# A change to a kernel

A Trainium2 kernel in Tile. Each change is traced through the code before it is run; then its result is given, and at the end why.

## The inputs

From the reference program:

~~~python
D_MODEL = 1024
BATCH = 1
SEQ = 512
DEPTH = 4
CHUNK = 64
N_MIXERS = 3
EPS = 1e-6
N_FOX = (DEPTH + 2) // 3
N_S5 = (DEPTH + 1) // 3
N_POOL = DEPTH // 3
FOX_HEADS = 16
FOX_HEAD_DIM = D_MODEL // FOX_HEADS
Q_BLOCK = 128
FOX_IN = 3 * D_MODEL + FOX_HEADS
FORGET_BIAS_CENTER = 3.0
S5_GROUP = 16
S5_GROUPS = D_MODEL // S5_GROUP
S5_STATE = 64
S5_DT_MIN = 1e-3
S5_DT_MAX = 1e-1
POOL_WINDOWS = (2, 4, 8, 16)
POOL_GROUPS = len(POOL_WINDOWS)
POOL_WIDTH = D_MODEL // POOL_GROUPS
D_FF = -(-8 * D_MODEL // (3 * 256)) * 256
F32 = jnp.float32
DEPTH_2 = 2
MLA_HEADS = 8
QK_NOPE_DIM = 64
QK_ROPE_DIM = 32
V_HEAD_DIM = 64
Q_LORA_RANK = 256
KV_LORA_RANK = 128
QK_HEAD_DIM = QK_NOPE_DIM + QK_ROPE_DIM
D_ATTN = MLA_HEADS * V_HEAD_DIM
ROPE_THETA = 10000.0
SSD_HEADS = 8
SSD_HEAD_DIM = 64
SSD_GROUPS = 2
SSD_STATE = 128
CONV_WIDTH = 4
CHUNK_2 = 128
D_SSD = SSD_HEADS * SSD_HEAD_DIM
D_CONV = D_SSD + 2 * SSD_GROUPS * SSD_STATE
D_MIX = D_ATTN + D_SSD
N_MOD = 6
def setup_inputs(seed=0):
    out = dict(first_inputs(seed))
    for name, value in second_inputs(seed + 1).items():
        if name != "x":
            out[name + "_2"] = value
    return out
def setup_inputs(seed=0):
    import zlib
    import numpy as np
    out = dict(_drawn_inputs(seed))
    spreads = {}
    factors = {'s5_a_re': 8.0,
     'pool_b': 8.0,
     'norm2_w_2': 2.722,
     'b_ada_2': 3.353,
     'q_a_norm_w_2': 8.0,
     'kv_a_norm_w_2': 8.0,
     'q_nope_norm_w_2': 8.0,
     'q_pe_norm_w_2': 8.0,
     'k_nope_norm_w_2': 8.0,
     'k_pe_norm_w_2': 8.0,
     'conv_b_2': 8.0,
     'd_skip_2': 3.04,
     'ssd_norm_w_2': 3.938}
    for name, (base, spread) in spreads.items():
        noise = np.random.default_rng([zlib.crc32(name.encode()), seed]).standard_normal(out[name].shape)
        drawn = base * np.exp(spread * noise) if base else spread * noise
        out[name] = __import__('jax').numpy.asarray(drawn.astype(out[name].dtype))
    for name, factor in factors.items():
        out[name] = (out[name] * factor).astype(out[name].dtype)
    return out
~~~

## The kernel

This version passes the check below. Parts that the changes do not touch are left out, as marked.

~~~python
from collections import deque
from contextlib import ExitStack
import numpy as np
import concourse.bass as bass
import concourse.tile as tile
from concourse import mybir
from concourse._compat import with_exitstack
F32 = mybir.dt.float32
F32R = mybir.dt.float32r
BF16 = mybir.dt.bfloat16
I32 = mybir.dt.int32
AF = mybir.ActivationFunctionType
ALU = mybir.AluOpType
AX = mybir.AxisListType
PSUM = bass.MemoryType.PSUM
DRAM = bass.MemoryType.DRAM
P = 128
S = 512
D = 1024
# ... lines 20 to 22 left out
NB = 4
# ... lines 24 to 26 left out
CH = 1024
# ... lines 28 to 30 left out
NJ = 64
NPAIR = 32
# ... lines 33 to 57 left out
):
    nc = tc.nc
    v, a, g_, pe, sp = nc.vector, nc.scalar, nc.gpsimd, nc.tensor, nc.sync
    cp = ctx.enter_context(tc.tile_pool(name="const", bufs=1))
# ... lines 62 to 64 left out
    ps = ctx.enter_context(tc.tile_pool(name="ps", bufs=1, space=PSUM))
    dr = ctx.enter_context(tc.tile_pool(name="dr", bufs=1, space=DRAM))
    def acc(name="acc"):
        return ps.tile([P, S], F32, name=name, tag="acc", bufs=4)
    def scp(name="sc"):
        return ps.tile([P, S], F32, name=name, tag="sc", bufs=2)
    def tpp(name="tp"):
        return ps.tile([P, S], F32, name=name, tag="tp", bufs=1)
    def pvp(name="pv"):
        return ps.tile([P, S], F32, name=name, tag="pv", bufs=1)
# ... lines 75 to 117 left out
    def wnext(n, *ks):
        s0 = st["slot"]
# ... lines 120 to 125 left out
        sl = slice(o * P, (o + n) * P)
# ... lines 127 to 131 left out
    def mm(o, l, r, s0, s1):
        pe.matmul(o, lhsT=l, rhs=r, start=s0, stop=s1)
# ... lines 134 to 142 left out
    def ts(out_, in_, s1, op0, s2=None, op1=None, eng=None):
        (eng or v).tensor_scalar(out=out_, in0=in_, scalar1=s1, scalar2=s2, op0=op0, **({"op1": op1} if op1 else {}))
    def stt(out_, in0, sc_, in1, op0, op1):
        v.scalar_tensor_tensor(out=out_, in0=in0, scalar=sc_, in1=in1, op0=op0, op1=op1)
    def tt(out_, in0, in1, op, eng=None):
        (eng or v).tensor_tensor(out=out_, in0=in0, in1=in1, op=op)
# ... lines 149 to 157 left out
        for c_ in (720, 120, 24, 6, 2, 1):
# ... lines 159 to 166 left out
        for p_ in PI2:
# ... lines 168 to 176 left out
    bg = deque()
# ... lines 178 to 181 left out
    def with_bg(th):
        out_ = []
# ... lines 184 to 196 left out
        for s_ in due[len(main)]:
# ... lines 198 to 212 left out
    def xk(k, sl=slice(None)):
        return X["h", k][:, sl], X["l", k][:, sl]
    def ntile(name, bufs=1, shape=(P, S), dtype=F32):
        return np_.tile(list(shape), dtype, name=name, tag=name, bufs=bufs)
# ... lines 217 to 229 left out
    def split_scaled(m, gcol, perm):
        src = x[:, m, :]
        h, l = new_X(m)
        hf = h.bitcast(F32)
        if perm:
            src, h, l, hf = perm_in(src), perm_out(h), perm_out(l), perm_out(hf)
        a.activation(h, src, AF.Copy, scale=gcol)
        v.scalar_tensor_tensor(out=l, in0=src, scalar=gcol, in1=hf, op0=ALU.mult, op1=ALU.subtract)
    def make_rstd(sq, perm=False, name="rstd", n=D):
        p_ = acc("nps")
        mm(p_, ones, sq, True, True)
        s_ = ntile("std")
        a.activation(s_, p_, AF.Sqrt, bias=epsc, scale=1.0 / n)
# ... lines 243 to 250 left out
    def ffn(name_gu, name_dn, lay, deferred, post):
        with tc.tile_pool(name="ffn", bufs=1, reuse_waits="tile") as fp:
            ph = fp.tile([P, KF, S], F32R, name="ph")
            pl = fp.tile([P, KF, S], F32R, name="pl")
            r = None
            for f in range(KF):
                pg, pu = acc("pg"), acc("pu")
                for t, c0 in ((pg, f * P), (pu, DFF + f * P)):
                    for k in range(KD):
                        w = wnext(1, ("t", name_gu, lay, k * P, c0))
                        p3(t, w, xk(k), k == 0, k == KD - 1)
                    if deferred and r is None:
                        r = make_rstd(nrm["sq"])
                t1 = fp.tile([P, S], F32, name="t1", tag="t1", bufs=2)
                t2 = fp.tile([P, S], F32, name="t2", tag="t2", bufs=2)
                if deferred:
                    v.tensor_tensor(out=t1, in0=pg, in1=r, op=ALU.mult)
                    a.activation(t1, t1, AF.Silu)
                    v.tensor_tensor(out=t2, in0=pu, in1=t1, op=ALU.mult)
                    g_.tensor_tensor(out=t2, in0=t2, in1=r, op=ALU.mult)
                else:
                    a.activation(t1, pg, AF.Silu)
                    v.tensor_tensor(out=t2, in0=pu, in1=t1, op=ALU.mult)
                a.activation(ph[:, f, :], t2, AF.Copy)
                v.tensor_tensor(out=pl[:, f, :], in0=t2, in1=ph[:, f, :].bitcast(F32), op=ALU.subtract)
                bgstep(3)
            for m in range(KD):
                po = acc("po")
                for f in range(KF):
                    w = wnext(1, ("t", name_dn, lay, f * P, m * P))
                    p3(po, w, (ph[:, f, :], pl[:, f, :]), f == 0, f == KF - 1)
                post(m, po)
                bgstep(3)
    def add_x(m, p_):
        v.tensor_tensor(out=x[:, m, :], in0=x[:, m, :], in1=p_, op=ALU.add)
    def attn_pair(pool, scores_of, c_of, v_of, OT, hp):
        units = [(hh, i) for i in range(NB) for hh in range(2)]
        stt = {}
        thunks = []
        def scores(u):
            hh, i = units[u]
            s_ = scp()
# ... lines 293 to 298 left out
            c_ = c_of(hh)
            if c_ is None:
                v.tensor_reduce(out=nm, in_=s_[:, :w], axis=AX.X, op=ALU.min)
                src = s_
            else:
                v.tensor_tensor_reduce(out=pr[:, :w], in0=s_[:, :w], in1=c_[:, :w], scale=1.0, scalar=3e38,
                                       op0=ALU.add, op1=ALU.min, accum_out=nm)
                src = pr
# ... lines 307 to 309 left out
        def trans(u):
# ... lines 311 to 316 left out
            pt = pool.tile([P, S], F32, name="pt", tag="pt", bufs=2)
# ... lines 318 to 324 left out
        def pv(u):
            hh, i = units[u]
            pt, rs = stt.pop(u)
            if u == 0:
                stt["o"] = pool.tile([P, NB, P], F32, name="ob", tag="ob", bufs=1)
# ... lines 330 to 343 left out
        for s_ in range(n + 2):
# ... lines 345 to 352 left out
    def out_steps(name, lay, rhs, post, open_=4, ktail=1):
        out_ = []
# ... lines 355 to 363 left out
        for m0 in range(0, KD, open_):
            for m in range(m0, m0 + open_):
                for k in range(KD - ktail):
                    out_.append(lambda m=m, k=k: step(m, range(k, k + 1)))
            for m in range(m0, m0 + open_):
                out_.append(lambda m=m: step(m, range(KD - ktail, KD)))
        return out_
    c_d = [dr.tile([16, S], F32, name=f"c_d{i}") for i in range(2)]
    def fox(lay, post):
        with tc.tile_pool(name="fox", bufs=1, reuse_waits="tile") as fp:
# ... lines 374 to 380 left out
            for k in range(KD):
                sl = slice(k * 16, k * 16 + 16)
                p3(pf[:16, :], (w[0][:, sl], w[1][:, sl]), xk(k), k == 0, k == KD - 1)
            walign(4)
            r = make_rstd(nrm["sq"])
            pc = acc("pc")
            for b in range(NB):
                mm(pc[:, b:b + 1], nrm["sq"][:, b * P:(b + 1) * P], ones[:, 0:1], True, True)
            rc = fp.tile([P, NB], F32, name="rc")
            a.activation(rc, pc[:, :NB], AF.Sqrt, bias=epsc, scale=1.0 / D)
            v.reciprocal(rc, rc)
            f, y, t, z = (
                fp.tile([P, S], F32, name=n_, tag=g0, bufs=2)[:16, :]
                for n_, g0 in (("f", "pr"), ("y", "pr"), ("t", "pt"), ("z", "pt"))
            )
            tt(f, pf[:16, :], r[:16, :], ALU.mult)
            ts(f, f, col("fox_b", lay)[:16], ALU.add)
            ts(y, f, -1.0, ALU.mult)
# ... lines 399 to 401 left out
            stt(y, f, 0.0, z, ALU.min, ALU.subtract)
            v.tensor_tensor_scan(z, ones[:16, 0:1].to_broadcast([16, S]), y, 0.0, ALU.mult, ALU.add)
            sp.dma_start(c_d[lay], z)
            for half in range(2):
                pss = [acc("pV") for _ in range(NB)]
                for k in range(KD):
                    w = wnext(4, *[("t", "fox_w_in", lay, k * P, 2 * D + half * 512 + c * P) for c in range(4)])
                    for b in range(NB):
                        p3(pss[b], xk(k, slice(b * P, (b + 1) * P)), w, k == 0, k == KD - 1)
                    bgstep()
                for b in range(NB):
                    a.activation(V[:, b, half * 512:half * 512 + 512], pss[b], AF.Copy, scale=rc[:, b:b + 1])
            HD = {}
            def proj(hp):
                out_ = []
                lo, hi = slice(0, 64), slice(64, P)
                def rt(name, n_=4):
                    return fp.tile([P, S], F32R, name=name, tag=name, bufs=n_)
                def load_c():
                    for hh in range(2):
                        t_ = fp.tile([P, S], F32, name="cbc", tag="cbc", bufs=3)
                        sp.dma_start(t_, c_d[lay][2 * hp + hh, :].partition_broadcast(P))
                        HD["c", hp, hh] = t_
                def qfin(p_):
                    t_ = fp.tile([P, S], F32, name="tq", tag="tq", bufs=1)
                    stt(t_, p_, -0.125, r, ALU.mult, ALU.mult)
                    for hh, own, oth in ((0, lo, hi), (1, hi, lo)):
                        q = rt("QA")
                        a.activation(q[own], t_[own], AF.Copy)
                        tt(q[oth], t_[own], q[own].bitcast(F32), ALU.subtract)
                        HD["q", hp, hh] = q
                def kfin(p_):
# ... lines 434 to 436 left out
                    for hh, own, oth in ((0, lo, hi), (1, hi, lo)):
                        ka = rt("KA")
                        a.activation(ka[own], t_[own], AF.Copy)
                        a.activation(ka[oth], t_[own], AF.Copy)
                        tt(kb[own], t_[own], ka[own].bitcast(F32), ALU.subtract)
                        HD["k", hp, hh] = ka
                    HD["kb", hp] = kb
                for which, fin in ((0, qfin), (1, kfin)):
                    hold = {}
                    def step(k, which=which, fin=fin, hold=hold):
                        if k == 0:
                            hold["p"] = acc("pq")
                            if which == 0:
                                load_c()
                        w = wnext(1, ("t", "fox_w_in", lay, k * P, which * D + hp * P))
# ... lines 452 to 454 left out
                    out_ += [lambda k=k, step=step: step(k) for k in range(KD)]
                return out_
            def attn(hp):
                def sc_(hh, o, ql, w):
                    w = max(w, 256)
                    own = slice(64, P) if hh else slice(0, 64)
                    q = HD["q", hp, hh]
                    mm(o[:, :w], q[:, ql], HD["k", hp, hh][:, :w], True, False)
                    mm(o[:, :w], q[own, ql], HD["kb", hp][own, :w], False, False)
# ... lines 464 to 467 left out
                main += with_bg(proj(hp))
            n_ = len(main) // KD
            lag = n_ // 4
            main += out_steps("fox_w_out", lay, lambda k: OT[k], post, ktail=2)
            mix_at(main, [(attn(hp), n_ * (hp + 1) + lag, n_ * (hp + 2) + (lag if hp < KD - 1 else 24 - n_))
                          for hp in range(KD)])
    def log1p(y, t, z):
        v.tensor_scalar(out=t, in0=y, scalar1=2.0, scalar2=None, op0=ALU.add)
        v.reciprocal(t, t)
        v.tensor_tensor(out=z, in0=y, in1=t, op=ALU.mult)
        v.tensor_tensor(out=y, in0=z, in1=z, op=ALU.mult)
        v.tensor_scalar(out=t, in0=y, scalar1=2.0 / 15, scalar2=None, op0=ALU.mult)
        for n in (13, 11, 9, 7, 5, 3):
            v.scalar_tensor_tensor(out=t, in0=t, scalar=2.0 / n, in1=y, op0=ALU.add, op1=ALU.mult)
        v.scalar_tensor_tensor(out=z, in0=t, scalar=2.0, in1=z, op0=ALU.add, op1=ALU.mult)
# ... lines 483 to 494 stand in the diff
            return bp.tile(list(shape), dtype, name="s5" + name, tag="s5" + name, bufs=bufs)
        def start():
            pr = mk("par", shape=(P, 3, NPAIR))
            sp.dma_start(pr, s5p)
            z_ = mk("z", shape=(16, P))
            g_.memset(z_, 0.0)
            for q in range(4):
                sp.dma_start(kp_d[q * 16:(q + 1) * 16, :, 0:P].rearrange("g c n -> c g n"),
                             z_.unsqueeze(1).to_broadcast([16, 16, P]))
            T["par"] = pr
            for nm in ("pr", "pi", "prn"):
                T[nm] = mk(nm, shape=(P, NPAIR, 9))
        def poles():
            pr = T["par"]
            are, aim, ldt = pr[:, 0, :], pr[:, 1, :], pr[:, 2, :]
            dt_, er, th = mk("dt"), mk("e"), mk("th")
# ... lines 511 to 520 stand in the diff
            v.memset(T["pr"][:, :, 0], 1.0)
            v.memset(T["pi"][:, :, 0], 0.0)
# ... lines 523 to 534 stand in the diff
            nr, ni = mk("nr"), T["pi"][:, :, 1]
            den, t_ = mk("den"), mk("t")
            cr, ci = mk("cr"), mk("ci")
            ts(nr, T["pr"][:, :, 1], -1.0, ALU.add)
            tt(den, are, are, ALU.mult)
            tt(t_, aim, aim, ALU.mult)
            tt(den, den, t_, ALU.add)
            v.reciprocal(den, den)
            tt(cr, nr, are, ALU.mult)
            tt(t_, ni, aim, ALU.mult)
            tt(cr, cr, t_, ALU.add)
            tt(cr, cr, den, ALU.mult)
            tt(ci, ni, are, ALU.mult)
            tt(t_, nr, aim, ALU.mult)
            tt(ci, ci, t_, ALU.subtract)
            tt(ci, ci, den, ALU.mult)
            T["cr"], T["ci"] = cr, ci
        def powers():
            r_, i_, t_ = T["pr"], T["pi"], mk("t")
            for n_ in range(2, 9):
                tt(r_[:, :, n_], r_[:, :, n_ - 1], r_[:, :, 1], ALU.mult)
                tt(t_, i_[:, :, n_ - 1], i_[:, :, 1], ALU.mult)
                tt(r_[:, :, n_], r_[:, :, n_], t_, ALU.subtract)
                tt(i_[:, :, n_], r_[:, :, n_ - 1], i_[:, :, 1], ALU.mult)
# ... lines 559 to 587 stand in the diff
            H = {}
            ps_ = slice(NB2 * q, NB2 * q + NB2)
            def load():
                H["bc"] = mk("bc", shape=(P, NB2, 4, 16), bufs=2)
                sp.dma_start(H["bc"], s5bc[:, ps_])
            def bbar():
                bc = H["bc"]
                sh = [P, NB2, 16]
                br, bi = bc[:, :, 0, :], bc[:, :, 1, :]
                cr = T["cr"][:, ps_].unsqueeze(2).to_broadcast(sh)
                ci = T["ci"][:, ps_].unsqueeze(2).to_broadcast(sh)
                o, t_ = mk("bb", shape=(P, 2, NB2, 16)), mk("t1", shape=tuple(sh))
                tt(o[:, 0], cr, br, ALU.mult)
                tt(t_, ci, bi, ALU.mult)
                tt(o[:, 0], o[:, 0], t_, ALU.subtract)
                tt(o[:, 1], cr, bi, ALU.mult)
                tt(t_, ci, br, ALU.mult)
                tt(o[:, 1], o[:, 1], t_, ALU.add)
                blk = mk("blk", shape=(P, 2, NB2, 32))
# ... lines 607 to 610 left out
            def wide(name, n_, pw, sgn, xr, xi, eng):
                sh = [P, NB2, n_, 16]
                o = [mk(name + str(i), shape=tuple(sh), bufs=1 if name == "bl" else 2) for i in range(2)]
                t_ = mk("tw" if eng is v else "twg", shape=tuple(sh))
                b4 = lambda ap: ap.unsqueeze(3).to_broadcast(sh)
                x4 = lambda ap: ap.unsqueeze(2).to_broadcast(sh)
                p_r, p_i, p_rn = (b4(T[k_][:, ps_, pw]) for k_ in ("pr", "pi", "prn"))
                tt(o[0], p_r, x4(xr), ALU.mult, eng)
                tt(t_, p_i, x4(xi), ALU.mult, eng)
                tt(o[0], o[0], t_, ALU.subtract, eng)
                tt(o[1], p_rn if sgn < 0 else p_r, x4(xi), ALU.mult, eng)
                tt(t_, p_i, x4(xr), ALU.mult, eng)
                tt(o[1], o[1], t_, ALU.subtract if sgn < 0 else ALU.add, eng)
                return o
            def bl():
                H["bl"] = wide("bl", 8, slice(7, None, -1), 1, H["bb"][:, 0], H["bb"][:, 1], v)
# ... lines 627 to 633 stand in the diff
                    for ri in range(2):
# ... lines 635 to 642 stand in the diff
                    for ri in range(2):
                        mm(p_[0:32, i * P:(i + 1) * P], H["blk"][:, ri, i, :],
                           H["cp"][ri][:, i, 0:8, :].rearrange("p t c -> p (t c)"), ri == 0, ri == 1)
                ev = mk("evk", shape=(32, NB2, P))
                a.activation(ev.rearrange("p i n -> p (i n)"), p_[0:32, :NB2 * P], AF.Copy)
                for par in range(2):
                    sp.dma_start(
                        kp_d[4 * q:4 * q + 4, :, P:2 * P].rearrange("(i two) c n -> two c i n", two=2)[par],
                        ev[par * 16:par * 16 + 16])
            return load, bbar, bl, cpow, mats, kmat
        def toep(Q):
            for s_ in range(8):
                sp.dma_start(tp_d[Q, s_ * 16:(s_ + 1) * 16],
                             kp_d[16 * Q:16 * Q + 16, :, P - 16 * s_:2 * P - 16 * s_].rearrange("g c n -> c g n"))
        blocks = [block(q) for q in range(16)]
        out_.append(blocks[0][0])
        for q in range(17):
            if q + 1 < 16:
                out_.append(blocks[q + 1][0])
            if q < 16:
                out_ += blocks[q][1:4]
            if q:
# ... lines 665 to 676 stand in the diff
            u = [ft(f"u{m}", (P, S)) for m in range(KD)]
# ... lines 678 to 755 stand in the diff
                    sp.dma_start(ym, y_d[8 * m:8 * m + 8].rearrange("g c t j -> (g c) (t j)"))
                    stt(ym, u[m], col("s5_d", m), ym, ALU.mult, ALU.add)
                    a.activation(ym, ym, AF.Gelu_apprx_tanh)
                    gh, gl = new_X(m)
                    a.activation(gh, ym, AF.Copy)
                    tt(gl, ym, gh.bitcast(F32), ALU.subtract)
            r = None
            for m in range(KD):
                p_ = acc("pu5")
                for k in range(KD):
                    w = wnext(1, ("t", "s5_w_in", lay, k * P, m * P))
                    p3(p_, w, xk(k), k == 0, k == KD - 1)
                if r is None:
# ... lines 769 to 788 stand in the diff
            for ks in ((0, 1, 2, 3), (4, 5), (6, 7)):
                if ks[0] == 4:
                    gelu(2)
                    ymat(3)
                if ks[0] == 6:
                    gelu(3)
                for m in range(first):
                    for which in range(2):
                        if ks[0] == 0:
                            hold[m, which] = acc("pgl") if len(hold) < 4 else scp("pgl")
                        for k in ks:
                            w = wnext(1, ("t", "s5_w_glu", lay, k * P, which * D + m * P))
                            p3(hold[m, which], w, xk(k), k == 0, k == KD - 1)
            def glu(m, pv_, pg):
                sg = ft("sg", (P, S), 2)
                a.activation(sg, pg, AF.Sigmoid)
# ... lines 805 to 808 left out
            for m in range(first, KD):
                pp = [acc("pv5"), acc("pg5")]
                order = [(which, k) for which in range(2) for k in range(KD)]
                if m == KD - 1:
                    order = [(which, k) for k in range(KD) for which in range(2)]
                for which, k in order:
                    w = wnext(1, ("t", "s5_w_glu", lay, k * P, which * D + m * P))
                    p3(pp[which], w, xk(k), k == 0, k == KD - 1)
                glu(m, *pp)
# ... lines 818 to 820 left out
    def pool_mix(lay, gi, post):
        with tc.tile_pool(name="pool", bufs=1, reuse_waits="tile") as fp:
# ... lines 823 to 825 left out
            for t in range(PAD):
                g_.memset(cnt[:, t:t + 1], 1.0 / (t + 1))
            bufs_ = {}
            for e in "vg":
                for i in range(2 if e == "v" else 2):
                    for n_ in ("h", "s", "t"):
                        t_ = fp.tile([P, PAD + S], F32, name=f"pl{e}{i}{n_}")
                        g_.memset(t_[:, :PAD], 0.0)
                        bufs_[e, i, n_] = t_
            cnt_e = {"v": 0, "g": 0}
            def window(k, e):
                gi_ = k // 2
                eng = v if e == "v" else g_
                b = cnt_e[e] % 2
                cnt_e[e] += 1
                h, s_, t_ = (bufs_[e, b, n_] for n_ in "hst")
                hv = h[:, PAD:]
                stt(hv, x[:, k, :], col("mix_g", gi * KD + k), r, ALU.mult, ALU.mult)
                src, dst = h, s_
                for lv in range(gi_ + 1):
                    sh = 1 << lv
                    tt(dst[:, PAD:], src[:, PAD:], src[:, PAD - sh:PAD + S - sh], ALU.add, eng)
                    src, dst = dst, (t_ if dst is s_ else s_)
                w = 2 << gi_
                o = dst[:, PAD:]
                tt(o[:, :w - 1], src[:, PAD:PAD + w - 1], cnt[:, :w - 1], ALU.mult)
                tt(o[:, :w - 1], o[:, :w - 1], hv[:, :w - 1], ALU.subtract)
                stt(o[:, w - 1:], src[:, PAD + w - 1:], 1.0 / w, hv[:, w - 1:], ALU.mult, ALU.subtract)
                xh, xl = new_X(k)
                a.activation(xh, o, AF.Copy)
                tt(xl, o, xh.bitcast(F32), ALU.subtract)
                return dst
            def prod(gr):
                for m in range(2):
                    p_ = acc("pp")
# ... lines 861 to 864 left out
                    y = fp.tile([P, S], F32, name="py", tag="py", bufs=2)
                    ts(y, p_, col("pool_b", km), ALU.add, col("pool_s", km), ALU.mult)
# ... lines 867 to 879 left out
    mod = cp.tile([P, 96], F32, name="mod")
    acol = cp.tile([P, 32], F32, name="acol")
    def modc(lay, which, k):
        i = lay * 48 + which * 8 + k
        return mod[:, i:i + 1]
    def ada_thunks(bp):
        T = {}
        W = 512
        part = bp.tile([P, 192], F32, name="adap")
        def load(i):
            T[i] = bp.tile([P, W], F32, name="adaw", tag="adaw", bufs=2)
            sp.dma_start(T[i], wada[i // 2, :, (i % 2) * W:(i % 2) * W + W])
        def start():
            T["c"] = bp.tile([P, D], F32, name="cbc")
            sp.dma_start(T["c"], crow[0, :].partition_broadcast(P))
            load(0)
        def act():
            a.activation(T["c"], T["c"], AF.Silu)
        def step(i):
            if i + 1 < 192:
                load(i + 1)
            j = bp.tile([P, W], BF16, name="adaj", tag="adaj", bufs=1)
            v.scalar_tensor_tensor(out=j, in0=T.pop(i), scalar=1.0, in1=T["c"][:, (i % 2) * W:(i % 2) * W + W],
                                   op0=ALU.mult, op1=ALU.mult, accum_out=part[:, i:i + 1])
        def end():
            p2 = part.rearrange("p (i two) -> p two i", two=2)
# ... lines 906 to 926 left out
        p_ = acc("nps2")
        mm(p_, ones, nrm["sq2"], True, True)
        t_ = ntile("std")
        tt(t_, r, r, ALU.mult)
        tt(t_, t_, p_, ALU.mult)
        a.activation(t_, t_, AF.Sqrt, bias=epsc, scale=1.0 / D)
# ... lines 933 to 951 left out
    def rope_thunks(bp, T):
        def load():
            T["pi"] = bp.tile([P, S], I32, name="pi", tag="adaw", bufs=2)
            sp.dma_start(T["pi"], pos[0, :].partition_broadcast(P))
        def build():
            th = bp.tile([P, S], F32, name="th", tag="adaw", bufs=2)
            sn, cs = T["c"][:, 0:S], T["c"][:, S:2 * S]
# ... lines 959 to 972 left out
    def open_late():
        late["p"] = p_ = ctx.enter_context(tc.tile_pool(name="late", bufs=1, reuse_waits="tile"))
# ... lines 975 to 979 left out
        t_ = pool.tile([P, P], F32, name=name)
# ... lines 981 to 986 left out
    def hybrid(lay, G, post):
        CS, CK, BQ, BK, BP = G
        W = "w_in_2"
        with tc.tile_pool(name="hyb", bufs=1, reuse_waits="tile") as fp:
            def ft(name, shape=(P, S), dtype=F32, **kw):
                return fp.tile(list(shape), dtype, name=name, **kw)
# ... lines 993 to 1011 left out
            def rms_small(p_sq, n, r_name="rs5"):
                s_ = ft("sd5", tag="sd5", bufs=2)
# ... lines 1014 to 1027 left out
            def latent(part):
# ... lines 1029 to 1049 left out
                else:
# ... lines 1051 to 1054 left out
                    r3 = rms_small(p3_, 1)
# ... lines 1056 to 1073 left out
            def dts():
# ... lines 1075 to 1078 left out
                t_, e_, z_, w_ = sm
# ... lines 1080 to 1108 left out
            def qk_pair(hp):
                out_ = []
                def qa_(hh):
                    h = 2 * hp + hh
                    H = {}
                    def s0():
# ... lines 1115 to 1121 left out
                    def s1():
# ... lines 1123 to 1129 left out
                def k_():
                    H = {}
                    def s0():
                        H["p"] = acc("pk")
                        c0 = 2 * hp * 128
# ... lines 1135 to 1138 left out
                    def s1():
# ... lines 1140 to 1142 left out
                        for hh in range(2):
                            kt[2 * hp + hh] = ft("kt", tag="kt", bufs=4)
                            sl = slice(hh * 64, hh * 64 + 64)
# ... lines 1146 to 1151 left out
            def ssd_chunk(c):
                cs = slice(c * P, (c + 1) * P)
                H = {}
# ... lines 1155 to 1189 left out
                def yoff():
                    p_ = acc("pyo")
                    for g in range(2):
                        mm(p_[:, g * 256:g * 256 + 256], Cf[g][:, cs], St[:, g * 256:g * 256 + 256], True, True)
                    t_ = ft("yo", tag="xy", bufs=2)
                    tt(v8(t_), v8(p_), h64(acs["ea"][:, c * 8:c * 8 + 8]), ALU.mult)
                    tt(y[:, c], y[:, c], t_, ALU.add, g_)
                def states():
                    p_ = acc("pst")
                    for g in range(2):
                        mm(p_[:, g * 256:g * 256 + 256], H["bt"][:, g * P:(g + 1) * P], H["xd"][:, g * 256:g * 256 + 256], True, True)
                    if c == 0:
                        a.activation(St, p_, AF.Copy)
# ... lines 1203 to 1211 left out
                out_ = []
                if c < NB - 1:
                    out_.append(t_b)
                out_ += [lambda: lmat(0), lambda: lmat(1), lambda: smat(0), lambda: smat(1)]
                if c:
                    out_.append(yoff)
                if c < NB - 1:
                    out_.append(states)
                out_ += [ydiag, gate]
                return out_
            ssq = ft("ssq", (P, 8))
            def ssd_out(cat):
                out_ = []
# ... lines 1225 to 1227 left out
                def nrm_(c):
                    for g in range(2):
                        gs = slice(g * 256, g * 256 + 256)
                        stt(y[:, c, gs], y[:, c, gs], ssq[:, c * 2 + g:c * 2 + g + 1], ssdw[:, gs], ALU.mult, ALU.mult)
                def fin(i):
# ... lines 1233 to 1236 left out
                    a.activation(cat[4 + i][0], p_, AF.Copy)
                    tt(cat[4 + i][1], p_, cat[4 + i][0].bitcast(F32), ALU.subtract)
# ... lines 1239 to 1251 left out
            for k in range(KD):
                w = wnext(4, *[("t", W, lay, k * P, 416 + c * P) for c in range(4)])
                for b in range(NB):
                    p3(pz[b], xk(k, slice(b * P, (b + 1) * P)), w, k == 0, k == KD - 1)
# ... lines 1256 to 1258 left out
            for b in range(NB):
                p_ = acc("pvv")
                p3(p_, [t_[:, b * P:(b + 1) * P] for t_ in kvn], wv, True, True)
                a.activation(V[:, b], p_, AF.Copy)
# ... lines 1263 to 1269 left out
            for hp in range(4):
                def sc_(hh, o, ql, w, hp=hp):
                    mm(o[:, :w], qt[2 * hp + hh][:, ql], kt[2 * hp + hh][:, :w], True, False)
                def ot(hp_):
                    cat[hp_] = new_X(hp_)
                    return cat[hp_]
                at = attn_pair(fp, sc_, lambda hh: None,
                               lambda j, hh, hp=hp: V[:, j, (2 * hp + hh) * 64:(2 * hp + hh) * 64 + 64], ot, hp)
                side = ssd[hp * n_ssd // 4:(hp + 1) * n_ssd // 4]
                if hp < 3:
                    nxt, both = qk_pair(hp + 1), []
                    for i in range(max(len(side), len(nxt))):
                        both += side[i:i + 1] + nxt[i:i + 1]
                    side = both
                mix(at, side)
# ... lines 1285 to 1298 left out
        return f
    def then(upd, fin):
        def f(m, p_):
            upd(m, p_)
            if fin is not None:
                fin(m)
        return f
    fd = finish_deferred
    f0 = fd("mix_g", 0)
    for m in range(KD):
        f0(m)
    if stage():
        with tc.tile_pool(name="s5t", bufs=1, side="right", reuse_waits="tile") as bp:
            bg.extend(s5_tables(bp))
            fox(0, then(add_x, fd("ffn_g", 0)))
# ... lines 1314 to 1320 stand in the diff
        ada_pool = ExitStack()
        bg.extend(ada_thunks(ada_pool.enter_context(tc.tile_pool(name="ada", bufs=1, side="right", reuse_waits="tile"))))
    if stage():
        ffn("ffn_w_gate_up", "ffn_w_down", 1, True, then(add_x, square_x))
    if stage():
        pool_mix(0, 2, then(add_x, fd2("ffn_g", 2)))
    if stage():
        ffn("ffn_w_gate_up", "ffn_w_down", 2, True, then(add_x, fd("mix_g", 3)))
    if upto > 8:
        open_late()
    if stage():
        fox(1, then(add_x, fd("ffn_g", 3)))
    if upto > 8:
        while bg:
            bgstep()
        ada_pool.close()
    if stage():
        ffn("ffn_w_gate_up", "ffn_w_down", 3, True, then(add_x, square_both if upto > 8 else None))
# ... lines 1339 to 1341 left out
    for lay in range(2):
        if stage():
# ... lines 1344 to 1346 left out
            hybrid(lay, G, then(gated(lay, 2), square_x))
        if stage():
            ada_split(lay, 1, make_rstd(nrm["sq"]))
            ffn("w_gate_up_2", "w_down_2", lay, False, then(gated(lay, 5), square_x if lay == 0 else None))
    for k in range(KD):
        sp.dma_start(out[k * P:(k + 1) * P, :], x[:, k, :])
def _w_tile(ins, key):
    if key is None:
        return np.zeros((P, P), np.float32)
    kind, name, lay = key[:3]
    w = ins[name][lay]
    if kind == "t":
        return w[key[3]:key[3] + P, key[4]:key[4] + P]
    if kind == "f":
        return w[:, 3 * D:3 * D + 16].reshape(KD, P, 16).transpose(1, 0, 2).reshape(P, P)
    if kind == "g":
# ... lines 1363 to 1365 left out
    for at, c0, n in picks:
        t[:, at:at + n] = w[r0:r0 + P, c0:c0 + n]
    return t
def _pack_weights(ins, keys, nchunk):
    w = np.zeros((nchunk, P, SLOTS, P), np.float32)
    for i, key in enumerate(keys):
# ... lines 1372 to 1374 left out
def _fm(vec):
    return np.asarray(vec).reshape(-1, P).T
def _pack_cols(ins):
    c = np.zeros((P, NCOLS), np.float32)
    def put(name, arr):
        at, n = COLS[name]
        c[:, at:at + n] = arr
    put("mix_g", np.concatenate([_fm(t) for t in ins["mix_norm_g"]], 1))
    put("ffn_g", np.concatenate([_fm(t) for t in ins["ffn_norm_g"]], 1))
    put("fin_g", _fm(ins["final_norm_g"]))
    put("s5_d", _fm(ins["s5_d"][0]))
    put("pool_b", _fm(ins["pool_b"][0]))
    put("pool_s", _fm(ins["pool_scale"][0]))
    put("n1", np.concatenate([_fm(t) for t in ins["norm1_w_2"]], 1))
    put("n2", np.concatenate([_fm(t) for t in ins["norm2_w_2"]], 1))
    put("b_ada", np.concatenate([_fm(t) for t in ins["b_ada_2"]], 1))
    put("qa_w", np.concatenate([_fm(t) for t in ins["q_a_norm_w_2"]], 1))
    put("kva_w", np.concatenate([_fm(t) for t in ins["kv_a_norm_w_2"]], 1))
# ... lines 1393 to 1401 left out
    put("conv_w", np.concatenate([_fm(ins["conv_w_2"][l][t]) for l in range(2) for t in range(4)], 1))
    put("conv_b", np.concatenate([_fm(t) for t in ins["conv_b_2"]], 1))
# ... lines 1404 to 1411 left out
def _consts():
# ... lines 1413 to 1416 left out
    return np.concatenate([eye, tri, mq, -mq.T], 1).astype(np.float32)
def _pair(t):
    return t.reshape(NPAIR, 2, 64, -1).transpose(1, 2, 0, 3).reshape(P, NPAIR, -1)
def _pack_s5(ins):
# ... lines 1421 to 1423 left out
    bc = np.stack([_pair(t) for t in (ins["s5_b_re"][0], ins["s5_b_im"][0], *ct)], 2)
    return np.ascontiguousarray(p), np.ascontiguousarray(bc)
def _arrays(ins, keys, nchunk):
    s5p, s5bc = _pack_s5(ins)
    return {
        "xT": np.ascontiguousarray(ins["x"][0].T),
# ... lines 1430 to 1443 left out
def _build(nchunk=NCHUNK, upto=99):
# ... lines 1445 to 1447 left out
    for name, shape in _SHAPES.items():
        if name == "wst":
            shape = (nchunk, P, CH)
        dt_ = mybir.dt.int32 if name == "pos" else F32
        aps.append(nc.dram_tensor(f"in_{name}_dram", shape, dt_, kind="ExternalInput").ap())
    aps.append(nc.dram_tensor("out_0_dram", (D, S), F32, kind="ExternalOutput").ap())
# ... lines 1454 to 1464 left out
~~~

## The check

Each version is built for the chip and then run in the instruction-level simulator with its race detector on. The run must end, and the outputs must be finite and agree with the reference within bounds. A version can fail by a data race, a semaphore race, a deadlock, NaN or inf, wrong values, a read of memory that it has not written, or a refusal by the build. The simulator fills memory that was never written with NaN and refuses most reads of bytes that still belong to an earlier tile. Tile gives a tile its slot at its first write; tiles of one tag take their slots in the order in which the code first writes them, while other ready work may be reordered; a deadlock over slots is found when the kernel is built. The race detector takes semaphore waits and drains, with what follows from them, as order. Queue order serves between TensorE's matmuls and transposes, except in the row-tile case below; on another engine it does not order a compute instruction's write after an earlier compute instruction's read, whatever the distance. It also counts as data races, when nothing orders them, two engines on one PSUM bank and 32-partition quadrant, reads included; two matmuls from different row tiles of one tiling mode into one bank and quadrant; and two Pool instructions in which different Q7 cores both read or both write the same 16 partitions, the cores being counted from each operand's start partition. A wait on an engine's compute instruction covers its earlier compute instructions. Most reads of SBUF or PSUM bytes last written under another tensor's name are refused, padding included.

## Change 1, to the kernel above

~~~diff
--- before.py
+++ after.py
@@ -483,12 +483,13 @@
     NQ = 4
     u_d = dr.tile([64, 16, L5, NJ], F32, name="u_d")
     y_d = dr.tile([64, 16, L5, NJ], F32, name="y_d")
-    bm_d = dr.tile([16, P, 2, 2, P], F32, name="bm_d")
-    cm_d = dr.tile([16, P, 2, 2, P], F32, name="cm_d")
+    bm_d = dr.tile([16, P, 4 * P], F32, name="bm_d")
+    cm_d = dr.tile([NQ, P, 16, P], F32, name="cm_d")
     kp_d = dr.tile([64, 16, 2 * P], F32, name="kp_d")
     tp_d = dr.tile([NQ, P, 16, P], F32, name="tp_d")
-    rot_d = dr.tile([8, P, 2, 4, NJ], F32, name="rot_d")
-    rho = cp.tile([P, NPAIR], F32, name="rho")
+    rot_d = dr.tile([NQ, 2, P, 16, NJ], F32, name="rot_d")
+    rho_d = dr.tile([P, NPAIR, 2], F32, name="rho_d")
+    turn0 = cp.tile([P, 2, NPAIR], F32, name="turn0")
     def s5_tables(bp):
         T = {}
         def mk(name, dtype=F32, shape=(P, NPAIR), bufs=1):
@@ -511,10 +512,14 @@
             exp_exact(dt_, ldt, mk)
             tt(er, are, dt_, ALU.mult)
             tt(th, aim, dt_, ALU.mult)
+            rho = mk("rho")
             ts(rho, er, 8.0, ALU.mult)
             exp_exact(rho, rho, mk)
+            for ri in range(2):
+                for par in range(2):
+                    sp.dma_start(rho_d[ri * 64:ri * 64 + 64, :, par], rho[par * 64:par * 64 + 64])
             exp_exact(er, er, mk)
-            sn, cs = mk("sin"), mk("cos")
+            cs, sn = turn0[:, 0, :], turn0[:, 1, :]
             sincos(sn, cs, th, mk)
             tt(T["pr"][:, :, 1], er, cs, ALU.mult)
             tt(T["pi"][:, :, 1], er, sn, ALU.mult)
@@ -523,12 +528,6 @@
             t_ = mk("t")
             for _ in range(3):
                 csquare(cs, sn, t_)
-            T["cs"], T["sn"] = cs, sn
-        def csquare(c_, s_, t_):
-            tt(t_, s_, s_, ALU.mult)
-            stt(s_, s_, 2.0, c_, ALU.mult, ALU.mult)
-            tt(c_, c_, c_, ALU.mult)
-            tt(c_, c_, t_, ALU.subtract)
         def coef():
             pr = T["par"]
             are, aim = pr[:, 0, :], pr[:, 1, :]
@@ -559,29 +558,6 @@
                 tt(t_, i_[:, :, n_ - 1], r_[:, :, 1], ALU.mult)
                 tt(i_[:, :, n_], i_[:, :, n_], t_, ALU.add)
             ts(T["prn"], r_, -1.0, ALU.mult)
-        def turns(q):
-            sl = slice(4 * q, 4 * q + 4)
-            o = mk("rot", shape=(P, 2, 4, NJ))
-            t_ = mk("tw", shape=(P, 4, NJ // 2))
-            pc, psn, pt = mk("pc", shape=(P, 4)), mk("ps", shape=(P, 4)), mk("pt", shape=(P, 4))
-            v.memset(o[:, 0, :, 0], 1.0)
-            v.memset(o[:, 1, :, 0], 0.0)
-            v.tensor_copy(pc, T["cs"][:, sl])
-            v.tensor_copy(psn, T["sn"][:, sl])
-            m = 1
-            while m < NJ:
-                c0, s0, c1, s1 = o[:, 0, :, 0:m], o[:, 1, :, 0:m], o[:, 0, :, m:2 * m], o[:, 1, :, m:2 * m]
-                bc = [t.unsqueeze(2).to_broadcast([P, 4, m]) for t in (pc, psn)]
-                tm = t_[:, :, 0:m]
-                tt(c1, c0, bc[0], ALU.mult)
-                tt(tm, s0, bc[1], ALU.mult)
-                tt(c1, c1, tm, ALU.subtract)
-                tt(s1, c0, bc[1], ALU.mult)
-                tt(tm, s0, bc[0], ALU.mult)
-                tt(s1, s1, tm, ALU.add)
-                csquare(pc, psn, pt)
-                m *= 2
-            sp.dma_start(rot_d[q], o)
         out_ = [start, poles, coef, powers]
         NB2 = 2
         def block(q):
@@ -627,7 +603,10 @@
             def cpow():
                 H["cp"] = wide("cp", 9, slice(0, 9), -1, H["bc"][:, :, 2, :], H["bc"][:, :, 3, :], g_)
                 for ri in range(2):
-                    sp.dma_start(cm_d[q, :, :, ri, :], H["cp"][ri][:, :, 1:9, :].rearrange("p i t c -> p i (t c)"))
+                    for par in range(2):
+                        g0 = 4 * (q % 4) + par
+                        sp.dma_start(cm_d[q // 4, ri * 64:ri * 64 + 64, g0:g0 + 3:2, :],
+                                     H["cp"][ri][par * 64:par * 64 + 64, :, 1:9, :].rearrange("p i t c -> p i (t c)"))
             def mats():
                 p_ = acc("s5p")
                 for i in range(NB2):
@@ -635,8 +614,11 @@
                         o0 = (i * 2 + ri) * P
                         pe.transpose(p_[:, o0:o0 + P], H["bl"][ri][:, i].rearrange("p t c -> p (t c)"), ident)
                 ev = mk("ev", shape=(P, 2 * NB2 * P))
-                a.activation(ev, p_, AF.Copy)
-                sp.dma_start(bm_d[q].rearrange("p i r n -> p (i r n)"), ev)
+                for i in range(NB2):
+                    sl = slice(i * 2 * P, (i + 1) * 2 * P)
+                    a.activation(ev[:, sl].rearrange("p (par r n) -> p r par n", par=2, r=2),
+                                 p_[:, sl].rearrange("p (r par n) -> p r par n", par=2, r=2), AF.Copy)
+                sp.dma_start(bm_d[q], ev)
             def kmat():
                 p_ = acc("s5k")
                 for i in range(NB2):
@@ -665,12 +647,52 @@
                 out_ += blocks[q - 1][4:]
             if q % 4 == 1 and q > 1:
                 out_.append(lambda Q=q // 4 - 1: toep(Q))
-            if q % 2 and q < 16:
-                out_.append(lambda q=q // 2: turns(q))
         out_.append(lambda: toep(3))
         return out_
+    def s5_turns(bp):
+        NP8 = 8
+        def turns(Q):
+            sl = slice(NP8 * Q, NP8 * Q + NP8)
+            def mk(name, shape):
+                return bp.tile(list(shape), F32, name="tr" + name, tag="tr" + name, bufs=1)
+            o = mk("o", (P, 2, NP8, NJ))
+            t_ = mk("t", (P, NP8, NJ // 2))
+            pc, psn, pt = mk("pc", (P, NP8)), mk("ps", (P, NP8)), mk("pt", (P, NP8))
+            v.memset(o[:, 0, :, 0], 1.0)
+            v.memset(o[:, 1, :, 0], 0.0)
+            v.tensor_copy(pc, turn0[:, 0, sl])
+            v.tensor_copy(psn, turn0[:, 1, sl])
+            m = 1
+            while m < NJ:
+                c0, s0, c1, s1 = o[:, 0, :, 0:m], o[:, 1, :, 0:m], o[:, 0, :, m:2 * m], o[:, 1, :, m:2 * m]
+                bc = [t.unsqueeze(2).to_broadcast([P, NP8, m]) for t in (pc, psn)]
+                tm = t_[:, :, 0:m]
+                tt(c1, c0, bc[0], ALU.mult)
+                tt(tm, s0, bc[1], ALU.mult)
+                tt(c1, c1, tm, ALU.subtract)
+                tt(s1, c0, bc[1], ALU.mult)
+                tt(tm, s0, bc[0], ALU.mult)
+                tt(s1, s1, tm, ALU.add)
+                csquare(pc, psn, pt)
+                m *= 2
+            def put(which, half, src):
+                for par in range(2):
+                    sp.dma_start(rot_d[Q, which, half * 64:half * 64 + 64, par:16:2, :], src[par * 64:par * 64 + 64])
+            put(0, 0, o[:, 0])
+            put(0, 1, o[:, 0])
+            put(1, 1, o[:, 1])
+            ng = mk("n", (P, NP8, NJ))
+            ts(ng, o[:, 1], -1.0, ALU.mult, eng=g_)
+            put(1, 0, ng)
+        return [lambda Q=Q: turns(Q) for Q in range(NQ)]
+    def csquare(c_, s_, t_):
+        tt(t_, s_, s_, ALU.mult)
+        stt(s_, s_, 2.0, c_, ALU.mult, ALU.mult)
+        tt(c_, c_, c_, ALU.mult)
+        tt(c_, c_, t_, ALU.subtract)
     def s5(lay, post):
-        GQ, PQ = 16, 8
+        GQ = 16
+        N16 = GQ * NJ
         with tc.tile_pool(name="s5", bufs=1, reuse_waits="tile") as fp:
             def ft(name, shape, bufs=1):
                 return fp.tile(list(shape), F32, name=name, tag=name, bufs=bufs)
@@ -678,78 +700,68 @@
             H = {}
             def dma(i):
                 return sp if i % 2 else a
-            def load_tab(Q):
-                for i, (kind, src) in enumerate((("b", bm_d), ("c", cm_d))):
-                    H[kind, Q] = ft("tb" + kind, (P, PQ, 2, P), 1 if kind == "b" else 2)
-                    for h in range(2):
-                        sp.dma_start(H[kind, Q][:, 4 * h:4 * h + 4].rearrange("p (q i) r n -> p q (i r n)", q=2),
-                                     src[4 * Q + 2 * h:4 * Q + 2 * h + 2].rearrange("q p i r n -> p q (i r n)"))
-                H["t", Q] = ft("tbt", (P, GQ, P), 2)
-                sp.dma_start(H["t", Q], tp_d[Q])
-                H["rot", Q] = ft("rot", (P, 2, PQ, NJ), 2)
-                for ri in range(2):
-                    sp.dma_start(H["rot", Q][:, ri].rearrange("p (q i) j -> p q i j", q=2),
-                                 rot_d[2 * Q:2 * Q + 2, :, ri].rearrange("q p i j -> p q i j"))
+            rho = ft("rho", (P, 64))
+            sp.dma_start(rho, rho_d.rearrange("p i r -> p (i r)"))
+            def load_b(Q):
+                H["b", Q] = ft("tbb", (P, GQ, P))
+                sp.dma_start(H["b", Q].rearrange("p (q n) m -> p q (n m)", q=4),
+                             bm_d[4 * Q:4 * Q + 4].rearrange("q p n -> p q n"))
+                H["rot", Q] = ft("rot", (P, 2, N16), 2)
+                sp.dma_start(H["rot", Q], rot_d[Q].rearrange("w p g j -> p w (g j)"))
+            def load_ct(Q):
+                for kind, src in (("c", cm_d), ("t", tp_d)):
+                    H[kind, Q] = ft("tb" + kind, (P, GQ, P))
+                    sp.dma_start(H[kind, Q], src[Q])
             def load_U(Q):
-                H["U", Q] = U = ft("U", (P, GQ, NJ), 2)
+                H["U", Q] = U = ft("U", (P, GQ, NJ), 3)
                 gs = slice(GQ * Q, GQ * Q + GQ)
                 for t in range(L5):
                     dma(t).dma_start(U[t * 16:(t + 1) * 16], u_d[gs, :, t, :].rearrange("g c j -> c g j"))
             def bmat(Q):
                 U, t_ = H["U", Q], H["b", Q]
                 H["pb", Q] = pb = [scp("pb") for _ in range(2)]
-                for i in range(PQ):
-                    for par in range(2):
-                        for ri in range(2):
-                            mm(pb[ri][par * 64:par * 64 + 64, i * NJ:(i + 1) * NJ],
-                               t_[:, i, ri, par * 64:par * 64 + 64], U[:, 2 * i + par, :], True, True)
+                for gl in range(GQ):
+                    mm(pb[gl // 8][:, (gl % 8) * NJ:(gl % 8 + 1) * NJ], t_[:, gl, :], U[:, gl, :], True, True)
             def scan(Q):
-                pb = H["pb", Q]
-                rot = H["rot", Q]
-                cs, sn = (rot[:, ri].rearrange("p i j -> p (i j)") for ri in range(2))
-                d0 = ft("d0", (P, PQ, NJ))
-                v.tensor_copy(d0, rho[:, PQ * Q:PQ * Q + PQ].unsqueeze(2).to_broadcast([P, PQ, NJ]))
-                v.memset(d0[:, :, 0:1], 0.0)
-                d0 = d0.rearrange("p i j -> p (i j)")
-                w_ = ft("w", (P, 2, S))
-                t_ = ft("wt", (P, 2, S))
-                tt(w_[:, 0], pb[0], cs, ALU.mult)
-                tt(t_[:, 0], pb[1], sn, ALU.mult)
-                tt(w_[:, 1], pb[1], cs, ALU.mult)
-                tt(t_[:, 1], pb[0], sn, ALU.mult)
-                tt(w_[:, 0], w_[:, 0], t_[:, 0], ALU.add)
-                tt(w_[:, 1], w_[:, 1], t_[:, 1], ALU.subtract)
-                for ri in range(2):
-                    v.tensor_tensor_scan(w_[:, ri], d0, w_[:, ri], 0.0, ALU.mult, ALU.add)
-                Z = ft("Z", (P, 2, PQ, NJ + 1), 2)
-                g_.memset(Z[:, :, :, 0:1], 0.0)
-                zv = [Z[:, ri, :, 1:] for ri in range(2)]
-                r3 = lambda ap: ap.rearrange("p (i j) -> p i j", i=PQ)
-                t2 = ft("wt", (P, 2, S))
-                tt(zv[0], r3(w_[:, 0]), r3(cs), ALU.mult, g_)
-                tt(t2[:, 0], w_[:, 1], sn, ALU.mult)
-                tt(zv[1], r3(w_[:, 0]), r3(sn), ALU.mult, g_)
-                tt(t2[:, 1], w_[:, 1], cs, ALU.mult)
-                tt(zv[0], zv[0], r3(t2[:, 0]), ALU.subtract)
-                tt(zv[1], zv[1], r3(t2[:, 1]), ALU.add)
+                pb, rot = H["pb", Q], H["rot", Q]
+                lo, hi = slice(0, 64), slice(64, P)
+                d0 = ft("d0", (P, GQ, NJ))
+                g_.tensor_copy(d0, rho[:, GQ * Q:GQ * Q + GQ].unsqueeze(2).to_broadcast([P, GQ, NJ]))
+                g_.memset(d0[:, :, 0:1], 0.0)
+                d0 = d0.rearrange("p g j -> p (g j)")
+                w_, t_ = ft("w", (P, N16)), ft("wt", (P, N16))
+                for h in range(2):
+                    sl = slice(h * S, (h + 1) * S)
+                    tt(t_[lo, sl], pb[h][hi], rot[hi, 1, sl], ALU.mult)
+                    tt(t_[hi, sl], pb[h][lo], rot[lo, 1, sl], ALU.mult)
+                    tt(w_[:, sl], pb[h], rot[:, 0, sl], ALU.mult)
+                    tt(w_[:, sl], w_[:, sl], t_[:, sl], ALU.add)
+                    v.tensor_tensor_scan(w_[:, sl], d0[:, sl], w_[:, sl], 0.0, ALU.mult, ALU.add)
+                Z = ft("Z", (P, GQ, NJ + 1), 2)
+                g_.memset(Z[:, :, 0:1], 0.0)
+                r3 = lambda ap: ap.rearrange("p (g j) -> p g j", j=NJ)
+                t2 = ft("wt", (P, N16))
+                for h in range(2):
+                    sl, gs = slice(h * S, (h + 1) * S), slice(h * 8, h * 8 + 8)
+                    tt(Z[:, gs, 1:], r3(w_[:, sl]), r3(rot[:, 0, sl]), ALU.mult, g_)
+                    tt(t2[lo, sl], w_[hi, sl], rot[hi, 1, sl], ALU.mult)
+                    tt(t2[hi, sl], w_[lo, sl], rot[lo, 1, sl], ALU.mult)
+                    tt(Z[:, gs, 1:], Z[:, gs, 1:], r3(t2[:, sl]), ALU.subtract)
                 H["Z", Q] = Z
             def ymat(Q):
                 pp = [tpp("py"), pvp("py")]
                 t_, c_, Z, U = H["t", Q], H["c", Q], H["Z", Q], H["U", Q]
                 for gl in range(GQ):
-                    i, par = divmod(gl, 2)
-                    hp_ = slice(par * 64, par * 64 + 64)
-                    o = pp[par][:, i * NJ:(i + 1) * NJ]
+                    o = pp[gl // 8][:, (gl % 8) * NJ:(gl % 8 + 1) * NJ]
                     mm(o, t_[:, gl, :], U[:, gl, :], True, False)
-                    for ri in range(2):
-                        mm(o, c_[hp_, i, ri, :], Z[hp_, ri, i, 0:NJ], False, ri == 1)
-                Y = ft("Y", (P, GQ, NJ), 1)
-                yv = Y.rearrange("p (i two) j -> p two i j", two=2)
-                for par in range(2):
-                    a.activation(yv[:, par], pp[par].rearrange("p (i j) -> p i j", i=PQ), AF.Copy)
+                    mm(o, c_[:, gl, :], Z[:, gl, 0:NJ], False, True)
+                Y = ft("Y", (P, N16))
+                for h in range(2):
+                    a.activation(Y[:, h * S:(h + 1) * S], pp[h], AF.Copy)
                 gs = slice(GQ * Q, GQ * Q + GQ)
+                yv = Y.rearrange("p (g j) -> p g j", j=NJ)
                 for t in range(L5):
-                    dma(t).dma_start(y_d[gs, :, t, :].rearrange("g c j -> c g j"), Y[t * 16:(t + 1) * 16])
+                    dma(t).dma_start(y_d[gs, :, t, :].rearrange("g c j -> c g j"), yv[t * 16:(t + 1) * 16])
             def gelu(Q):
                 for m in (2 * Q, 2 * Q + 1):
                     ym = ft("ym", (P, S), 2)
@@ -769,20 +781,24 @@
                     r = make_rstd(nrm["sq"], perm=True)
                 tt(u[m], p_, r, ALU.mult)
                 sp.dma_start(u_d[8 * m:8 * m + 8].rearrange("g c t j -> (g c) (t j)"), u[m])
-                if m % 2:
-                    load_U(m // 2)
-                if m in (1, 3, 5):
-                    load_tab(m // 2)
-                if m in (3, 5, 7):
-                    bmat(m // 2 - 1)
-                    scan(m // 2 - 1)
-                if m in (5, 7):
-                    ymat(m // 2 - 2)
+                if m % 2 == 0:
+                    continue
+                Q = m // 2
+                load_U(Q)
+                if Q:
+                    bmat(Q - 1)
+                load_b(Q)
+                if Q:
+                    scan(Q - 1)
+                if Q > 1:
+                    ymat(Q - 2)
+                if Q:
+                    load_ct(Q - 1)
             gelu(0)
-            load_tab(3)
+            bmat(3)
             ymat(2)
-            bmat(3)
             scan(3)
+            load_ct(3)
             gelu(1)
             first = 3
             hold = {}
@@ -1314,7 +1330,9 @@
             while bg:
                 bgstep()
     if stage():
-        ffn("ffn_w_gate_up", "ffn_w_down", 0, True, then(add_x, fd("mix_g", 1, True)))
+        with tc.tile_pool(name="s5r", bufs=1, side="right", reuse_waits="tile") as bp:
+            bg.extend(s5_turns(bp))
+            ffn("ffn_w_gate_up", "ffn_w_down", 0, True, then(add_x, fd("mix_g", 1, True)))
     if stage():
         s5(0, then(add_x_perm, fd2("ffn_g", 1)))
     if upto > 8:
~~~

### Trace

**Step 1. The hunks in order.**
- DRAM: `bm_d` becomes [16,P,512] and `cm_d` [4,P,16,P]. `rot_d` becomes [4,2,P,16,64], and `rho_d` [P,32,2] is new. In pool `cp`, `turn0` [P,2,32] replaces `rho` [P,32].
- `poles`: `rho` becomes a table-pool tile with four DMAs out. `cs`/`sn` are views of `turn0`.
- `csquare` moves outward, and `turns` leaves the table list.
- `cpow`: four strided stores into `cm_d`. `mats`: two permuting activations, one store.
- `s5_turns`: four thunks on a right-side pool "s5r", run under ffn 0.
- `s5`: partitions now mean (re/im, state) per group. `load_b`, `load_ct`, `bmat`, `scan` and `ymat` are rewritten, with tags tbb 1, tbc 1, tbt 1, rot 2, U 3, Z 2. The loop order changes.

**Step 2. Names.** Is `csquare` bound when `poles` calls it? `poles` is a thunk popped during `fox`, long after the enclosing body has run `def csquare`. Its `tt` and `stt` are the outer helpers. `T["cs"]` and `PQ` have no remaining printed reader. In `poles`, `rho = mk("rho")` precedes its use. In `s5`, `rho = ft("rho", (P, 64))` precedes `scan`. All are bound.

**Step 3. `rho_d`.** `rho_d[ri * 64:ri * 64 + 64, :, par]` takes `rho[par * 64:par * 64 + 64]`, both [64,32]. The four (ri, par) combinations cover every element, so nothing is unwritten when `s5` loads it. Column 2i+par is the group, the same in both partition halves. The destination's last dim has step 2: one 4-byte descriptor per element, 2048 per DMA, 128 per engine on 16 engines, far below 65,535. The Trainium skill (DMA: Bandwidth & Descriptors) calls this form slow, not illegal. Whether the builder needs a permission for it lies in unseen lines.

**Step 4. `turn0`.** `sincos` writes both views, and `pr[1]`, `pi[1]` use them at angle θ. Three `csquare` calls then give 8θ, which is the step over L5 = 8. `turns(Q)` reads columns 8Q..8Q+7, the last being 24..31. `turn0` lives in `cp`, so closing the table pool does not free it.

**Step 5. `cm_d` indices.** At q=0, g0 is 0 or 1, and the slices 0:3:2 and 1:4:2 give groups {0,2} and {1,3}. At q=6, Q=1 and g0 is 8 or 9. At q=15, g0 is 12 or 13, and 13:16:2 gives {13,15}, inside 16. Each slice has two entries, matching NB2=2 pairs. The source `[..., 1:9, :]` flattens to 128. Rows 0–63 hold cp[0] (real) and rows 64–127 hold cp[1], which `sgn < 0` makes `prn*xi - p_i*xr`, the negated imaginary part. So one K=128 product gives Re(CZ), as the two K=64 products did.

**Step 6. `bm_d`.** Transposes fill columns (i, ri, par, n). The activation reads "(r par n)" and writes "(par r n)", both viewed as p r par n = [128,2,2,64]. Thus `ev` is (i, par, r, n), and i=0,1 cover all 512 columns. ScalarE may read PSUM and writes SBUF here, with three free dims. `load_b` views its tile as [P,4,512] from four blocks, so the group is 4q'+2i+par and the column is (r n). A suspected swap of par and r would need the two patterns to disagree on their named axes; they do not.

**Step 7. `s5_turns`.** Doubling runs m=1,2,4,...,32 and fills 64 columns; `t_` has 32, enough for m=32. `put` sends [64,8,64] into `par:16:2`, which has eight entries. The calls (0,0), (0,1), (1,1), (1,0) write every element: cos in both halves, +sin in the high half, -sin in the low. `ng` is computed on Pool from SBUF with all operands starting at partition 0, so each core keeps its own partitions. Next Q's rewrite of single-buffered `o` waits on the DMAs through Tile, and those DMAs need only `o` or `ng`: no cycle. `ffn` calls `bgstep(3)` 22+8 times. The body of `bgstep` is left out, but even one thunk per call drains four.

**Step 8. `scan` algebra.** Low: w = re·cos + im·(+sin), since `rot[hi, 1]` is +sin. High: w = im·cos + re·(-sin), since `rot[lo, 1]` is -sin. This is the old forward rotation. Back: low Z = w0·cos - w1·sin; high Z = w1·cos - (w0·(-sin)) = w1·cos + w0·sin. It matches as well. `d0` is rho per group with column 0 zero, so the scan resets at each group, and a half starts at group 8 with initial 0.0.

**Step 9. `scan` operands.** In `tt(t_[lo, sl], pb[h][hi], rot[hi, 1, sl], ...)` one input is PSUM and one SBUF, both starting at 64, with output at 0. In `t2`, `w_[hi]` and `rot[hi]` both start at 64: the same quadrant, so the VectorE page's hang rule for two SBUF inputs has no such instruction. The shifted output has the form of `tt(q[oth], t_[own], q[own]...)`, and the model on that page makes it a held instruction, not a wrong one. The Pool operations touch no PSUM and start at partition 0.

**Step 10. PSUM.** `bmat` writes eight disjoint 64-column pieces per bank, each a complete single matmul; clearing bits leaves data alone. `ymat` issues start then accumulate on the same columns before the next group starts, so no later `first_mm` intervenes. K is 128 throughout, leaving no differing row tiles. `Z[:, gl, 0:NJ]` reads column 0 (memset) and columns 1..63, all written.

**Step 11. Slots.** At m=1: U0, b0, rot0. At m=3: U1, bmat 0, b1 (b0 released), rot1, scan 0, ct0. At m=5: U2 (third slot), bmat 1, b2, rot2 (rot0 released by scan 0), scan 1, ymat 0, ct1. At m=7: U3 needs U0, released by ymat 0 in the previous trip; then bmat 2, b3, rot3, scan 2, ymat 1, ct2. Afterwards come bmat 3, ymat 2, scan 3, ct3 and later ymat 3. Z2 and Z3 reuse slots released by ymat 0 and 1. `pb` 3 follows scan 2, and "pgl" follows scan 3. Every awaited reader comes earlier in the code.

**Step 12. Data order and space.** gelu(0) and gelu(1) follow ymat 0 and 1; gelu(2) follows ymat 2; gelu(3) follows ymat 3. `s5` pool: -16 KiB (tbc, tbt), +8 (rot), +4 (U), +2 (d0), +0.25 (rho), a net shrink. "s5r" is about 7.1 KiB beside ffn; the ada pool (4 + 4 + 1 + 0.75 KiB) already stands beside ffn 1. `cp` grows 128 bytes; its total cannot be formed.

**Step 13. Weighing.** No fault was found. The riskiest new access is the pair of cross-half products using signed sine; it is closed by `put(1, 1, o[:, 1])` and `put(1, 0, ng)`. Remaining doubt is the build's view of the element-strided `rho_d` store and unseen helpers. The forecast is that the version passes.

Verdict before the run: it passes the check (chance of passing: 87 in 100).

### Result

The version passed the check.

## Why change 1 passed

A near version deadlocked:

~~~text
DeadlockException: Deadlock detected!
Tile tro_4120 (needed by I-4121, InstTensorScalarPtr from kernel.py::144) is waiting for a slot of tag 'tro' (without tag= or offset=, a tile's tag is its name) of pool 's5r' (bufs=1); all of that tag's slots are held by tro_4045.
Tile trps_4206 (needed by I-4211, InstTensorCopy from kernel.py::664) is waiting for a slot of tag 'trps' (without tag= or offset=, a tile's tag is its name) of pool 's5r' (bufs=1); all of that tag's slots are held by trps_4127.
[cut]
~~~

From that version to this one (the hunks that bear on the fault; 3 others are left out):

~~~diff
--- before.py
+++ after.py
@@ -682,7 +682,7 @@
             put(0, 1, o[:, 0])
             put(1, 1, o[:, 1])
-            ng = mk("o", (P, 2, NP8, NJ))
-            ts(ng[:, 0], o[:, 1], -1.0, ALU.mult, eng=g_)
-            put(1, 0, ng[:, 0])
+            ng = mk("n", (P, NP8, NJ))
+            ts(ng, o[:, 1], -1.0, ALU.mult, eng=g_)
+            put(1, 0, ng)
         return [lambda Q=Q: turns(Q) for Q in range(NQ)]
     def csquare(c_, s_, t_):
~~~

The easiest place to break is slot turnover in the new single-buffered pool. `mk` in `s5_turns` gives every tile `bufs=1`, and the last product reads `o[:, 1]` while it fills the negated copy. The passing version takes that copy from its own tag: `ng = mk("n", (P, NP8, NJ))`.

In the near version the copy was `mk("o", (P, 2, NP8, NJ))`. Its first write, `ts(ng[:, 0], o[:, 1], ...)`, needed the slot of tag `tro`. That slot could be freed only after the same instruction had read `o`. The message shows this: `tro_4120`, needed by I-4121 (InstTensorScalarPtr), waits while `tro_4045` holds the slot. The `trps` wait is likely the queue of later `turns` calls backing up behind it.

The rule comes from the check's text (a slot is given at the first write) and from the message. With tag "n", the next `o` waits only for the accesses of the old one, the last of them the `ts` and the `put` DMAs, and none of these needs the new `o`.

The main data risk is the signed sine. `put(1, 1, o[:, 1])` and `put(1, 0, ng)` give the cross-half products their signs.

The near diff also changes the `rot`, `U` and `Z` buffer counts and the load order in `s5`. The printed part of the message names none of them; that code without those edits but with tag "n" was not run.

The trace in hindsight. The forecast was right. Step 7 decided the deadlock question: it found that `o`'s rewrite waits on DMAs that "need only `o` or `ng`: no cycle". It did not remark that the separate tag of `ng` is what makes this true. Step 11 closed the slots of `s5`, and step 8 the signs. Step 12's sum holds: -16 + 8 + 4 + 2 + 0.25 is -1.75 KiB.

Step 7 leaned on the left-out body of `bgstep`, step 4 on left-out `sincos`. Step 3 left open whether the builder accepts the element-strided `rho_d` store; the pass settles that, and also the space doubt about `cp`. It settles nothing about the chip.

To carry over. When a helper makes tiles with one buffer per tag, check each instruction that writes a new tile while reading an earlier one: the two must not share a one-slot tag, or the write waits for its own read.
